# Buffer tags of the second-half MLA latent tiles and the group-0 up-projection weights, and PE ordering of the second set of latent transposes

A Trainium2 kernel in Tile, reviewed for correctness before it was run.

## The reference

~~~python
import jax, jax.numpy as jnp
from jax import lax
import numpy as np
D_MODEL = 1024
BATCH = 1
SEQ = 1024
DEPTH = 1
CHUNK = 64
LEFT_CHUNKS = 8
BAND = (LEFT_CHUNKS + 1) * CHUNK
Q_BLOCK = 128
MLA_HEADS = 8
MLA_Q_RANK = 256
MLA_KV_RANK = 128
MLA_NOPE = 64
MLA_ROPE = 32
MLA_QK = MLA_NOPE + MLA_ROPE
MLA_V = 64
ROPE_THETA = 10000.0
CA_HEADS = 8
CA_HEAD_DIM = 64
REL_CLIP = 128
D_MIX = MLA_HEADS * MLA_V + CA_HEADS * CA_HEAD_DIM
D_IN = MLA_Q_RANK + MLA_KV_RANK + MLA_ROPE + 3 * CA_HEADS * CA_HEAD_DIM
D_FF = 2816
CONV_WIDTH = 3
N_MOD = 6
EPS = 1e-6
NEG_INF = -1e30
kernel_name = "hybrid_mla_chunkband_convffn_adaln"
def rmsnorm(x, g):
    xf = x.astype(jnp.float32)
    y = xf * lax.rsqrt(jnp.mean(xf * xf, axis=-1, keepdims=True) + EPS)
    return (y * g.astype(jnp.float32)).astype(x.dtype)
def modulate(h, shift, scale):
    return h * (1 + scale[:, None, :]) + shift[:, None, :]
def rope(x, positions):
    half = x.shape[-1] // 2
    inv = jnp.power(ROPE_THETA, -jnp.arange(half, dtype=jnp.float32) / half)
    ang = positions.astype(jnp.float32)[..., None] * inv
    cos = jnp.cos(ang)[:, :, None, :]
    sin = jnp.sin(ang)[:, :, None, :]
    xf = x.astype(jnp.float32)
    x1, x2 = xf[..., :half], xf[..., half:]
    out = jnp.concatenate([x1 * cos - x2 * sin, x2 * cos + x1 * sin], axis=-1)
    return out.astype(x.dtype)
def mla_attention(q, k, v):
    B, S, H, Dq = q.shape
    nqb = S // Q_BLOCK
    scale = Dq ** -0.5
    key_chunk = jnp.arange(S) // CHUNK
    qb = q.reshape(B, nqb, Q_BLOCK, H, Dq).swapaxes(0, 1)
    def block(args):
        qi, i = args
        s = jnp.einsum('bqhd,bkhd->bhqk', qi, k,
                       preferred_element_type=jnp.float32) * scale
        q_chunk = (i * Q_BLOCK + jnp.arange(Q_BLOCK)) // CHUNK
        mask = key_chunk[None, :] <= q_chunk[:, None]
        s = jnp.where(mask[None, None], s, NEG_INF)
        p = jax.nn.softmax(s, axis=-1).astype(v.dtype)
        return jnp.einsum('bhqk,bkhd->bqhd', p, v)
    o = lax.map(block, (qb, jnp.arange(nqb)))
    return o.swapaxes(0, 1).reshape(B, S, H * v.shape[-1])
def chunk_attention(q, k, v, rel_bias):
    B, S, H, D = q.shape
    nc = S // CHUNK
    pad = LEFT_CHUNKS * CHUNK
    scale = D ** -0.5
    k_pad = jnp.pad(k, ((0, 0), (pad, 0), (0, 0), (0, 0)))
    v_pad = jnp.pad(v, ((0, 0), (pad, 0), (0, 0), (0, 0)))
    qi = jnp.arange(CHUNK)
    kj = jnp.arange(BAND)
    rel = (pad + qi[:, None]) - kj[None, :]
    bias = rel_bias[:, jnp.clip(rel, -REL_CLIP, REL_CLIP) + REL_CLIP].astype(jnp.float32)
    qc = q.reshape(B, nc, CHUNK, H, D).swapaxes(0, 1)
    def one_chunk(args):
        qch, ci = args
        kb = lax.dynamic_slice_in_dim(k_pad, ci * CHUNK, BAND, axis=1)
        vb = lax.dynamic_slice_in_dim(v_pad, ci * CHUNK, BAND, axis=1)
        s = jnp.einsum('bqhd,bkhd->bhqk', qch, kb,
                       preferred_element_type=jnp.float32) * scale + bias[None]
        valid = kj >= (LEFT_CHUNKS - ci) * CHUNK
        s = jnp.where(valid[None, None, None, :], s, NEG_INF)
        p = jax.nn.softmax(s, axis=-1).astype(vb.dtype)
        return jnp.einsum('bhqk,bkhd->bqhd', p, vb)
    o = lax.map(one_chunk, (qc, jnp.arange(nc)))
    return o.swapaxes(0, 1).reshape(B, S, H * D)
def causal_dwconv(u, w, b):
    S = u.shape[1]
    up = jnp.pad(u, ((0, 0), (CONV_WIDTH - 1, 0), (0, 0)))
    out = up[:, 0:S] * w[0]
    for j in range(1, CONV_WIDTH):
        out = out + up[:, j:j + S] * w[j]
    return out + b
def setup_inputs(seed: int = 0) -> dict:
    key = jax.random.key(seed)
    ks = jax.random.split(key, 24)
    f32 = jnp.float32
    def nrm(k, shape, fan_in):
        return jax.random.normal(k, shape, f32) * (fan_in ** -0.5)
    def gain(k, shape):
        return 1.0 + 0.05 * jax.random.normal(k, shape, f32)
    L = DEPTH
    x = jax.random.normal(ks[0], (BATCH, SEQ, D_MODEL), f32)
    c = jax.random.normal(ks[1], (BATCH, D_MODEL), f32)
    offsets = jax.random.randint(ks[2], (BATCH, 1), 0, 4096, dtype=jnp.int32)
    positions = (offsets + jnp.arange(SEQ, dtype=jnp.int32)[None, :]).astype(jnp.int32)
    return {
        "x": x,
        "c": c,
        "positions": positions,
        "w_ada": nrm(ks[3], (L, D_MODEL, N_MOD * D_MODEL), D_MODEL),
        "b_ada": 0.02 * jax.random.normal(ks[4], (L, N_MOD * D_MODEL), f32),
        "g_attn_norm": gain(ks[5], (L, D_MODEL)),
        "w_in": nrm(ks[6], (L, D_MODEL, D_IN), D_MODEL),
        "g_q_latent": gain(ks[7], (L, MLA_Q_RANK)),
        "g_kv_latent": gain(ks[8], (L, MLA_KV_RANK)),
        "w_q_up": nrm(ks[9], (L, MLA_Q_RANK, MLA_HEADS * MLA_QK), MLA_Q_RANK),
        "w_kv_up": nrm(ks[10], (L, MLA_KV_RANK, MLA_HEADS * (MLA_NOPE + MLA_V)), MLA_KV_RANK),
        "g_mla_q": gain(ks[11], (L, MLA_QK)),
        "g_mla_k": gain(ks[12], (L, MLA_QK)),
        "g_ca_q": gain(ks[13], (L, CA_HEAD_DIM)),
        "g_ca_k": gain(ks[14], (L, CA_HEAD_DIM)),
        "rel_bias": 0.5 * jax.random.normal(ks[15], (L, CA_HEADS, 2 * REL_CLIP + 1), f32),
        "w_out": nrm(ks[16], (L, D_MIX, D_MODEL), D_MIX),
        "g_mlp_norm": gain(ks[17], (L, D_MODEL)),
        "w_up": nrm(ks[18], (L, D_MODEL, 2 * D_FF), D_MODEL),
        "conv_w": nrm(ks[19], (L, CONV_WIDTH, 2 * D_FF), CONV_WIDTH),
        "conv_b": 0.02 * jax.random.normal(ks[20], (L, 2 * D_FF), f32),
        "w_down": nrm(ks[21], (L, D_FF, D_MODEL), D_FF),
    }
def reference(x, c, positions, w_ada, b_ada, g_attn_norm, w_in, g_q_latent, g_kv_latent,
              w_q_up, w_kv_up, g_mla_q, g_mla_k, g_ca_q, g_ca_k, rel_bias, w_out,
              g_mlp_norm, w_up, conv_w, conv_b, w_down):
    B, S, _ = x.shape
    split_pts = [MLA_Q_RANK, MLA_Q_RANK + MLA_KV_RANK, MLA_Q_RANK + MLA_KV_RANK + MLA_ROPE]
    for l in range(DEPTH):
        mod = jnp.dot(jax.nn.silu(c), w_ada[l]) + b_ada[l]
        sh_a, sc_a, g_a, sh_m, sc_m, g_m = jnp.split(mod, N_MOD, axis=-1)
        h = modulate(rmsnorm(x, g_attn_norm[l]), sh_a, sc_a)
        proj = jnp.dot(h, w_in[l])
        q_lat, kv_lat, k_rope, ca_qkv = jnp.split(proj, split_pts, axis=-1)
        q = jnp.dot(rmsnorm(q_lat, g_q_latent[l]), w_q_up[l]).reshape(B, S, MLA_HEADS, MLA_QK)
        kv = jnp.dot(rmsnorm(kv_lat, g_kv_latent[l]), w_kv_up[l]).reshape(B, S, MLA_HEADS, MLA_NOPE + MLA_V)
        k_nope, v = kv[..., :MLA_NOPE], kv[..., MLA_NOPE:]
        k = jnp.concatenate(
            [k_nope, jnp.broadcast_to(k_rope[:, :, None, :], (B, S, MLA_HEADS, MLA_ROPE))], axis=-1)
        q = rmsnorm(q, g_mla_q[l])
        k = rmsnorm(k, g_mla_k[l])
        q = jnp.concatenate([q[..., :MLA_NOPE], rope(q[..., MLA_NOPE:], positions)], axis=-1)
        k = jnp.concatenate([k[..., :MLA_NOPE], rope(k[..., MLA_NOPE:], positions)], axis=-1)
        o_mla = mla_attention(q, k, v)
        ca = ca_qkv.reshape(B, S, 3, CA_HEADS, CA_HEAD_DIM)
        cq = rmsnorm(ca[:, :, 0], g_ca_q[l])
        ck = rmsnorm(ca[:, :, 1], g_ca_k[l])
        cv = ca[:, :, 2]
        o_ca = chunk_attention(cq, ck, cv, rel_bias[l])
        mixed = jnp.dot(jnp.concatenate([o_mla, o_ca], axis=-1), w_out[l])
        x = x + g_a[:, None, :] * mixed
        h = modulate(rmsnorm(x, g_mlp_norm[l]), sh_m, sc_m)
        u = causal_dwconv(jnp.dot(h, w_up[l]), conv_w[l], conv_b[l])
        gate, val = jnp.split(u, 2, axis=-1)
        x = x + g_m[:, None, :] * jnp.dot(jax.nn.silu(gate) * val, w_down[l])
    return x
_drawn_inputs = setup_inputs
def setup_inputs(seed=0):
    import zlib
    import numpy as np
    out = dict(_drawn_inputs(seed))
    spreads = {}
    factors = {'g_attn_norm': 8.0,
     'g_q_latent': 8.0,
     'g_kv_latent': 5.771,
     'g_mla_q': 8.0,
     'g_mla_k': 8.0,
     'g_ca_q': 8.0,
     'g_ca_k': 8.0,
     'conv_b': 18.254,
     'g_mlp_norm': 6.295}
    for name, (base, spread) in spreads.items():
        noise = np.random.default_rng([zlib.crc32(name.encode()), seed]).standard_normal(out[name].shape)
        drawn = base * np.exp(spread * noise) if base else spread * noise
        out[name] = __import__('jax').numpy.asarray(drawn.astype(out[name].dtype))
    for name, factor in factors.items():
        out[name] = (out[name] * factor).astype(out[name].dtype)
    return out
~~~

## The kernel before

This version passed the check below.

Parts that the change does not touch are left out, as marked.

~~~python
import contextlib
import math
from contextlib import ExitStack
import numpy as np
import concourse.bacc as bacc
import concourse.bass as bass
import concourse.tile as tile
from concourse import mybir
from concourse.bass_utils import run_bass_kernel_spmd
from concourse.masks import make_identity
F32 = mybir.dt.float32
F32R = mybir.dt.float32r
F16 = mybir.dt.float16
BF16 = mybir.dt.bfloat16
I32 = mybir.dt.int32
AF = mybir.ActivationFunctionType
ALU = mybir.AluOpType
AX = mybir.AxisListType
PSUM = bass.MemoryType.PSUM
MUL, ADD, SUB, MIN, MAX = ALU.mult, ALU.add, ALU.subtract, ALU.min, ALU.max
P = 128
D = 1024
S = 1024
NT = S // P
ND = D // P
FF = 2816
NF = FF // P
EPS = 1e-6
BIG = 1e30
MASK = 2.0 ** 100
QR, KVR, ROPE, NOPE, VD = 256, 128, 32, 64, 64
QK = NOPE + ROPE
HD = 64
NM = QR + KVR + ROPE
GRP = 2
GSTEP, LAG = 2, 4
NPRE = 10
DEPTH = 3
OFF_S, OFF_P, OFF_V = 400, 200, 200
P_BUFS, HL_BUFS, TB = 3, 4, 1
MODE_C = "1111"
MODE_M = "1111"
PSCALE, VSCALE = 2.0 ** 15, 2.0 ** 14
R_CA, R_MLA = 1.9, 0.5
C_C, C_GA, C_GM, C_B, C_GQL, C_GKL = 0, 8, 16, 24, 72, 74
C_CAQ, C_CAK, C_MQ, C_MK = 75, 76, 77, 78
C_INV, C_RQ, C_RK = 79, 95, 127
C_RB = 159
C_CV = 167
NC_PACK = C_CV + 44 * 4
TWO_PI = 2.0 * math.pi
MAGIC = 12582912.0
def _grid(x, q):
    return round(x / q) * q
def layer_kernel(ctx, tc, I, out):
    nc = tc.nc
    pe, act, dve, pool, sp = nc.tensor, nc.scalar, nc.vector, nc.gpsimd, nc.sync
    def f32(ap):
        return ap.bitcast(F32)
# ... lines 60 to 70 left out
    cst = ctx.enter_context(tc.tile_pool(name="cst", bufs=1))
    dram = ctx.enter_context(tc.tile_pool(name="dram", bufs=1, space=bass.MemoryType.DRAM))
    oT_d = dram.tile([ND, P, S], F32, name="oT_d")
    part_d = dram.tile([NT, P, D], F32, name="part_d")
    ga_d = dram.tile([P, D], F32, name="ga_d")
    x1_d = dram.tile([NT, P, D], F32, name="x1_d")
    g_d = dram.tile([7, NF // 2, P, 512], F32, name="g_d")
    pk = cst.tile([P, C_CV], F32, name="pk")
    sp.dma_start(pk[:], I["pack"][:, :C_CV])
    pos_i = cst.tile([P, NT], I32, name="pos_i")
    ident = cst.tile([P, P], F32, name="ident")
    make_identity(nc, ident)
    ones = cst.tile([P, P], F32, name="ones")
    pool.memset(ones[:], 1.0)
    nhalf = cst.tile([P, 1], F32, name="nhalf")
    pool.memset(nhalf[:], -0.5)
    modT = cst.tile([P, 4, ND], F32, name="modT")
    cs = cst.tile([P, ND], F32, name="cs")
    act.activation(cs[:], pk[:, C_C:C_C + ND], AF.Silu)
    gk_ca = cst.tile([P, 1], F32, name="gk_ca")
    dve.scalar_tensor_tensor(gk_ca[:], pk[:, C_CAQ:C_CAQ + 1], -(HD ** -0.5),
                             pk[:, C_CAK:C_CAK + 1], op0=MUL, op1=MUL)
    gk_m = cst.tile([P, 1], F32, name="gk_m")
# ... lines 94 to 101 left out
    right = tc.tile_pool(name="hw", bufs=1, side="right")
    hw = right.__enter__()
    att_pg = tc.tile_pool(name="apg", bufs=1, side="left")
    apg = att_pg.__enter__()
    tabq = apg.tile([P, NT, 64], F32, name="tabq")
    tabk = apg.tile([P, NT, 64], F32, name="tabk")
    kr = apg.tile([P, NT, ROPE], F32, name="kr")
    ssr = cst.tile([P, NT], F32, name="ssr")
    psA = tc.tile_pool(name="psA", bufs=1, space=PSUM)
    ps = psA.__enter__()
    startp = tc.tile_pool(name="start", bufs=1, side="left")
    st = startp.__enter__()
    def rtile(name, shape=(P, 512), dt=F32):
        return apg.tile(list(shape), dt, name=name, tag="R", bufs=4)
    def qtile(name):
        return apg.tile([P, 512], F32, name=name, tag="sq", bufs=2)
    def atile(name):
        return apg.tile([P, 512], F32, name=name, tag="A", bufs=4)
    def pgtile(shape, dt, name):
        return apg.tile(shape, dt, name=name, tag="pg", bufs=6)
    def gemm3(pt, pairs, start=True, stop=True):
        n = len(pairs)
        for i, (sh, sl, mh, ml) in enumerate(pairs):
            pe.matmul(pt, sh, mh, start=(start and i == 0), stop=False)
            pe.matmul(pt, sh, ml, start=False, stop=False)
            last = pe.matmul(pt, sl, mh, start=False, stop=(stop and i == n - 1))
        anchor["pe"] = last.ins
    trail = []
    def gemm3_f(pt, pairs, step=GSTEP):
        n, w = len(pairs), pt.shape[-1]
        for i0 in range(0, n, step):
            part = pairs[i0:i0 + step]
            if len(trail) > LAG:
                with tc.issue_after(trail[-1 - LAG]):
                    gemm3(pt, part, i0 == 0, i0 + step >= n)
            else:
# ... lines 138 to 144 left out
    def load_steps(tiles, name, src, ncol, he="a", ssw=None):
        for k in range(ND):
            if ncol <= 256:
                w = hw.tile([P, 2, 256], F32R, name=f"{name}s{k}", tag="ws", bufs=16)
                hi, lo = w[:, 0, :ncol], w[:, 1, :ncol]
            else:
                wh = hw.tile([P, 512], F32R, name=f"{name}h{k}", tag="ws", bufs=16)
                wl = hw.tile([P, 512], F32R, name=f"{name}l{k}", tag="ws", bufs=16)
                hi, lo = wh[:, :ncol], wl[:, :ncol]
            for c0 in range(0, ncol, 256):
                c = slice(c0, min(c0 + 256, ncol))
                raw = hw.tile([P, 256], F32, name=f"{name}r{k}_{c0}", tag="wr", bufs=3)
# ... lines 157 to 167 left out
    def load_ada(dd, c):
        w = st.tile([P, 2, 512], F32, name=f"adaw_{dd}_{c}", tag="wa", bufs=5)
# ... lines 170 to 174 left out
    ssx = cst.tile([P, NT], F32, name="ssx")
    rx = cst.tile([P, NT], F32, name="rx")
    for t in range(NT):
        xt = pgtile([P, D], F32, f"x{t}") if t < 4 else st.tile([P, D], F32, name=f"x{t}", tag="x", bufs=4)
        sp.dma_start(xt[:], I["x"][t * P:(t + 1) * P, :])
        xs.append(xt)
    for t in range(NT):
        xt = xs[t]
        junk = st.tile([P, D], mybir.dt.bfloat16, name=f"xj{t}", tag="hv", bufs=2)
# ... lines 184 to 186 left out
    def mod_transpose(src, k, h, row, pspool, psum_tag, pb, hpool, tag, tmp, nbuf, veng, leng):
        pt = pspool.tile([P, 512], F32, name=f"ht_ps{row}_{k}_{h}", tag=psum_tag, bufs=pb)
        for j in range(4):
            pe.transpose(pt[:, j * P:(j + 1) * P], src(j), ident[:])
        pg = hpool.tile([P, 2, 512], F32R, name=f"hT{row}_{k}_{h}", tag=tag, bufs=nbuf)
        a, b = modT[:, row, k:k + 1], modT[:, row + 1, k:k + 1]
        anchor["act"] = act.activation(pg[:, 0], pt[:], AF.Identity, scale=a, bias=b).ins
        v = tmp.tile([P, 512], F32, name=f"hv{row}_{k}_{h}", tag="hv", bufs=2)
# ... lines 195 to 203 left out
    qk0 = [ps.tile([P, 1024], F32, name=f"qk0_{i}", tag="S", bufs=2) for i in range(2)]
    accs = {}
    ssw0 = cst.tile([P, ND], F32, name="ssw0")
    wv0, wv0r = [], []
    def wv0_load():
        with tc.issue_after(anchor["ada"]):
            for k in range(ND):
                r = st.tile([P, 256], F32, name=f"wv0_r{k}", tag="wvr", bufs=8)
                anchor["sp"] = sp.dma_start(r[:], I["w_v"][0][:, k, :]).ins
                wv0r.append(r)
    def wv0_split(k):
        w = hw.tile([P, 2, 256], F32R, name=f"wv0_s{k}", tag="ws", bufs=16)
        junk = st.tile([P, 512], F32, name=f"wv0_j{k}", tag="wvj", bufs=1)
        with tc.issue_after(anchor["lov"]), tc.issue_after(anchor["lop"]):
            hi_of("v", w[:, 0], wv0r[k][:])
            lo_of("p", w[:, 1], wv0r[k][:], w[:, 0])
# ... lines 220 to 222 left out
    def ada_pair(dd):
        acc = rtile(f"adacc_{dd}")
        for k in range(ND):
            w = wada[dd, k // 2][:, k % 2]
# ... lines 227 to 232 left out
    for d in range(ND):
# ... lines 234 to 240 left out
        pt = ps.tile([P, 512], F32, name=f"p_ada{d}", tag="mm", bufs=2)
        for i in range(2):
            c0 = half * 256 + i * P
            pe.matmul(pt[:, i:i + 1], accs[dd][:, c0:c0 + P], ones[:, 0:1], start=True, stop=True)
        tmp = cst.tile([P, 1], F32, name=f"adat{d}", tag="adat", bufs=2)
        dve.tensor_scalar(tmp[:], pt[:, 0:1], pk[:, C_B + 8 + d:C_B + 9 + d], 1.0, op0=ADD, op1=ADD)
# ... lines 247 to 260 left out
    att = tc.tile_pool(name="att", bufs=1, side="left", reuse_waits="tile")
    at = att.__enter__()
    vscale = {}
    def pow2_scale(nm, ssw, b2, n, fac):
        t = cst.tile([P, 3, ND], F32, name=f"vs{nm}")
        dve.tensor_tensor(t[:, 0, :n], ssw, b2, op=MUL)
        pt = ps.tile([P, 512], F32, name=f"vsp{nm}", tag="mm", bufs=2)
        pe.matmul(pt[:, :n], ones[:], t[:, 0, :n], start=True, stop=True)
        dve.tensor_reduce(t[:, 1, 0:1], pt[:, :n], axis=AX.X, op=ADD)
        dve.tensor_scalar(t[:, 1, 0:1], t[:, 1, 0:1], fac, 1e-30, op0=MUL, op1=ADD)
        pool.tensor_tensor(t[:, 1, 1:2], t[:, 1, 0:1], nhalf[:], op=ALU.pow)
        ab = cst.tile([P, 2], F32, name=f"vab{nm}")
# ... lines 273 to 279 left out
    hb = cst.tile([P, ND], F32, name="hb")
    dve.tensor_tensor(hb[:], modT[:, 1, :], modT[:, 1, :], op=MUL)
    hb2 = cst.tile([P, ND], F32, name="hb2")
    dve.tensor_tensor(hb2[:], modT[:, 0, :], modT[:, 0, :], op=MUL)
    dve.scalar_tensor_tensor(hb[:], hb[:], 1.0 / D, hb2[:], op0=MUL, op1=ADD)
    gb2 = cst.tile([P, 1], F32, name="gb2")
    dve.tensor_tensor(gb2[:], pk[:, C_GKL:C_GKL + 1], pk[:, C_GKL:C_GKL + 1], op=MUL)
    def qk_norm(src_psum, nm, qn, j0, eng=pool):
        raw = rtile(f"raw{nm}")
        act.activation(raw[:], src_psum, AF.Copy)
        sq = qtile(f"sq{nm}")
        anchor["act"] = act.activation(sq[:], raw[:], AF.Square).ins
        ss = cst.tile([P, 8], F32, name=f"ss{nm}", tag="ss", bufs=4)
        r = cst.tile([P, 8], F32, name=f"r{nm}", tag="rr", bufs=4)
# ... lines 294 to 306 left out
    def coming(key):
        if key not in ahead:
# ... lines 309 to 313 left out
            else:
                ssw = cst.tile([P, ND], F32, name=f"ssw{key[1]}")
# ... lines 316 to 318 left out
    def one_ahead(key):
        g, tiles, _ = coming(key)
        if len(tiles) < (4 if key == "m" else ND):
            with tc.issue_after(anchor["act"]):
                next(g)
    def weights(key):
        g, tiles, ssw = coming(key)
        with tc.issue_after(anchor["act"]):
            for _ in g:
                pass
        return tiles, ssw
    def f_qk(p):
        with tc.issue_after(r_last):
            w, _ = weights(f"qk{p}")
        for h in range(2):
            qns[p, h] = pgtile([P, 4, 256], F32, f"qn{p}_{h}")
        for t in range(0, NT, 2):
            pt = ps.tile([P, 512], F32, name=f"ipq{p}_{t}", tag="mm", bufs=2)
            yield from proj2(pt, t, w, 256)
            qk_norm(pt[:], f"{p}_{t}", qns[p, t // 4], t % 4)
    def f_v(pp):
        w, ssw = weights(f"v{pp}") if pp else (wv0, ssw0)
        for t in range(0, NT, 2):
            h, j = divmod(t, 4)
            if t == 0:
                for i in range(2):
                    vts[2 * pp + i] = apg.tile([P, NT, 2, 2, 64], F16, name=f"v{2 * pp + i}", tag="v16", bufs=3)
            pt = ps.tile([P, 512], F32, name=f"ipv{pp}_{t}", tag="mm", bufs=2)
# ... lines 347 to 360 left out
    ex = cst.tile([P, 1], F32, name="ex")
    with tc.issue_after(anchor["act"]):
        act.activation(ex[:], nhalf[:], AF.Exp)
    def f_ada():
        steps = [(m, n, k) for m in (2, 3, 4) for n in range(2) for k in range(ND)]
        wt = {}
        def load(i):
            if i < len(steps):
                m, n, k = steps[i]
                wt[i] = atile(f"aw{m}_{n}_{k}")
                c0 = m * D + n * 512
                with tc.issue_after(anchor["sp"]):
                    sp.dma_start(wt[i][:], I["w_ada"][k * P:(k + 1) * P, c0:c0 + 512])
        for i in range(2):
# ... lines 375 to 377 left out
        for i, (m, n, k) in enumerate(steps):
            if k == 0:
                acc = atile(f"aacc{m}_{n}")
            load(i + 2)
            with tc.issue_after(anchor["dve"]):
                if k == 0:
                    dve.tensor_scalar(acc[:], wt[i][:], cs[:, 0:1], None, op0=MUL)
# ... lines 385 to 390 left out
            pt = ps.tile([P, 512], F32, name=f"p_ada{m}_{n}", tag="mm", bufs=2)
# ... lines 392 to 396 left out
            else:
                for j in range(4):
                    pe.matmul(pt[:, j:j + 1], acc[:, j * P:(j + 1) * P], ones[:, 0:1], start=True, stop=True)
                act.activation(modT[:, 3 if m == 3 else 2, 4 * n:4 * n + 4], pt[:, 0:4], AF.Copy)
            yield 0
# ... lines 402 to 405 left out
    def gate_bcast(pt, acc, c0, w, alloc):
        br = alloc(f"brow{c0}")
        sp.dma_start(br[0:1, :w], I["b_ada"][:, c0:c0 + w])
        dve.tensor_tensor(acc[0:1, :w], acc[0:1, :w], br[0:1, :w], op=ADD)
        pe.matmul(pt, ones[:], acc[:, :w], start=True, stop=True)
    latT, lat = {}, {}
    def rope_apply(o, x, tab, t, nh, tmp, eng=pool):
# ... lines 413 to 418 left out
        eng.tensor_tensor(o[:, :, 0:16], a[:, :, 0:16], b[:, :, 16:32], op=SUB)
        eng.tensor_tensor(o[:, :, 16:32], a[:, :, 16:32], b[:, :, 0:16], op=ADD)
    def f_m():
        for _ in rope[0]:
            pass
        w, _ = weights("m")
        for t in range(NT):
            h, j = divmod(t, 4)
            sl = slice(j * P, (j + 1) * P)
            pt = ps.tile([P, 512], F32, name=f"mp_{t}", tag="mm", bufs=2)
            yield from gemm3_f(pt[:, :NM], [(hT[k, h][:, 0, sl], hT[k, h][:, 1, sl]) + w[k] for k in range(ND)])
            raw = rtile(f"lat_{t}")
            act.activation(raw[:, :NM], pt[:, :NM], AF.Copy)
            sq = qtile(f"msq_{t}")
            ss = cst.tile([P, 2], F32, name=f"mss_{t}", tag="ss", bufs=4)
            r = cst.tile([P, 2], F32, name=f"mr_{t}", tag="rr", bufs=4)
            act.activation(sq[:, :QR], raw[:, :QR], AF.Square, accum_out=ss[:, 0:1])
            act.activation(sq[:, QR:QR + KVR], raw[:, QR:QR + KVR], AF.Square, accum_out=ss[:, 1:2])
            act.activation(sq[:, QR + KVR:NM], raw[:, QR + KVR:NM], AF.Square, accum_out=ssr[:, t:t + 1])
            pool.tensor_scalar(ss[:, 0:1], ss[:, 0:1], 1.0 / QR, EPS, op0=MUL, op1=ADD)
            rsqrt_mean(r[:], ss[:], KVR, cols=slice(1, 2))
            pool.tensor_scalar(raw[:, :QR], raw[:, :QR], r[:, 0:1], 1.0, op0=MUL, op1=MUL)
            pool.tensor_scalar(raw[:, QR:QR + KVR], raw[:, QR:QR + KVR], r[:, 1:2], 1.0, op0=MUL, op1=MUL)
            rope_apply(kr[:, t:t + 1, :], raw[:, QR + KVR:NM].unsqueeze(1), tabk, t, 1, raw[:, NM:NM + 64])
            lat[t] = raw
            if t == 5:
                up_raw(0, atile)
            if t == 3:
                yield from lat_pages(0)
    def lat_pages(h):
        for b in range(3):
            ptt = ps.tile([P, 512], F32, name=f"lt_ps{h}_{b}", tag="T", bufs=TB)
            for jj in range(4):
                pe.transpose(ptt[:, jj * P:(jj + 1) * P], lat[4 * h + jj][:, b * P:(b + 1) * P], ident[:])
            pg = pgtile([P, 2, 512], F32R, f"latT{h}_{b}")
            gain = pk[:, C_GQL + b:C_GQL + b + 1]
            act.activation(pg[:, 0], ptt[:], AF.Copy, scale=gain)
            dve.scalar_tensor_tensor(pg[:, 1], ptt[:], gain, f32(pg[:, 0]), op0=MUL, op1=SUB)
            latT[b, h] = pg
            yield 436
    def rope_tables():
# ... lines 460 to 485 left out
        pf = cst.tile([P, NT], F32, name="pf")
# ... lines 487 to 528 left out
    G = {}
    def g4(shape, dt, name):
        return G["4"].tile(shape, dt, name=name, tag="G4", bufs=8)
    def g3(shape, dt, name):
        return G["3"].tile(shape, dt, name=name, tag="G3", bufs=16)
    mq, mk, mv = {}, {}, {}
    upraw, wo_n0, oca_in = {}, [], {}
    def up_raw(gr, alloc):
        rs = [alloc(f"wqr{gr}_{k}") for k in range(2)] + [alloc(f"wkr{gr}")]
        for k in range(2):
# ... lines 539 to 541 left out
    def up_scale(gr):
        raw = upraw[gr][2]
        ssw = cst.tile([P, 1], F32, name=f"sswm{gr}")
# ... lines 545 to 548 left out
    def f_up(gr):
        if gr == 0:
            right.__exit__(None, None, None)
            for i in "4v3":
                G["cm" + i] = tc.tile_pool(name="gp" + i, bufs=1, side="right", reuse_waits="tile")
# ... lines 554 to 565 left out
        if gr == 0:
            up_scale(gr)
            second = lat_pages(1)
        sc = vscale["m", gr][0]
        for t in range(NT):
            h, j = divmod(t, 4)
            sl = slice(j * P, (j + 1) * P)
            if gr == 0 and t == NT - 3:
                up_raw(1, atile)
                up_scale(1)
            if gr == 1 and 2 <= t < 6:
# ... lines 577 to 580 left out
            if t % 2 == 0:
                mq[gr, t // 2] = g3([P, 2, 4, QK], F32, f"qn{gr}_{t}")
                mk[gr, t // 2] = g3([P, 2, 4, QK], F32, f"kn{gr}_{t}")
                mv[gr, t // 2] = G["v"].tile([P, 2, 4, 2, 64], F16, name=f"vt{gr}_{t}", tag="Gv", bufs=8)
            pt = ps.tile([P, 512], F32, name=f"qu{gr}_{t}", tag="mm", bufs=2)
            yield from gemm3_f(pt[:], [(latT[k, h][:, 0, sl], latT[k, h][:, 1, sl], wq[k][:, 0], wq[k][:, 1])
                                for k in range(2)])
            rq = rtile(f"uqr{gr}_{t}")
            act.activation(rq[:], pt[:], AF.Copy)
            rq4 = rq[:].rearrange("p (a b) -> p a b", a=4)
            sq = qtile(f"usq{gr}_{t}")
            act.activation(sq[:, :384].rearrange("p (a b) -> p a b", a=4), rq4[:, :, :QK], AF.Square)
            ss = cst.tile([P, 8], F32, name=f"uss{gr}_{t}", tag="ss", bufs=4)
            r = cst.tile([P, 8], F32, name=f"ur{gr}_{t}", tag="rr", bufs=4)
            dve.tensor_reduce(ss[:, 0:4], sq[:, :384].rearrange("p (a b) -> p a b", a=4), axis=AX.X, op=ADD)
            dve.tensor_tensor(rq4[:, :, NOPE:], rq4[:, :, NOPE:],
                              tabq[:, t:t + 1, :].to_broadcast([P, 4, 64]), op=MUL)
            dve.tensor_tensor(rq4[:, :, NOPE:QK], rq4[:, :, NOPE:QK], rq4[:, :, QK:], op=ADD)
            pt = ps.tile([P, 512], F32, name=f"ku{gr}_{t}", tag="mm", bufs=2)
            yield from gemm3_f(pt[:], [(latT[2, h][:, 0, sl], latT[2, h][:, 1, sl], wk[:, 0], wk[:, 1])])
            if gr == 0 and t < 3:
                yield next(second)
            p4 = pt[:].rearrange("p (a b) -> p a b", a=4)
            raw = rtile(f"kraw{gr}_{t}", (P, 516))
            r3 = raw[:, :256].rearrange("p (a b) -> p a b", a=4)
            act.activation(r3, p4[:, :, 0:NOPE], AF.Copy)
            s3 = raw[:, 256:516].rearrange("p (a b) -> p a b", a=4)
            act.activation(s3[:, :, NOPE], ssr[:, t:t + 1].to_broadcast([P, 4]), AF.Copy)
            act.activation(s3[:, :, :NOPE], r3, AF.Square)
            dve.tensor_reduce(ss[:, 4:8], s3, axis=AX.X, op=ADD)
            rsqrt_mean(r[:], ss[:], QK)
            v_t = mv[gr, t // 2][:, t % 2]
            act.activation(v_t[:, :, 0, :], p4[:, :, NOPE:], AF.Copy, scale=sc)
# ... lines 614 to 620 left out
    def load_wo(k0, n, he, le, nk=4):
        ws = []
        for k in range(k0, k0 + nk):
            raw = atile(f"wor{k}_{n}")
            sl = slice(n * 512, (n + 1) * 512)
            sp.dma_start(raw[:], I["w_out"][k * P:(k + 1) * P, sl])
            w = g4([P, 2, 512], F32R, f"wo{k}_{n}")
            hi_of(he, w[:, 0], raw[:])
            with tc.issue_after(anchor["hll"]) if le == "v" else contextlib.nullcontext():
                lo_of(le, w[:, 1], raw[:], w[:, 0])
            ws.append(w)
        return ws
    def oca_fetch(t):
        oca_in[t] = rtile(f"cl{t}", (P, 4, P), F32R)
        sp.dma_start(f32(oca_in[t][:]), oT_d[4:8, :, t * P:(t + 1) * P].rearrange("k p t -> p k t"))
    def oca_split(t):
        lo, hi = oca_in[t], rtile(f"ch{t}", (P, 4, P), F32R)
        hi_of("a", hi[:], f32(lo[:]))
        lo_of("p", lo[:], f32(lo[:]), hi[:])
        oca_in[t] = hi, lo
    def f_oca():
        ws = [wo_n0, load_wo(4, 1, "a", "p")]
        for t in range(NT):
# ... lines 644 to 648 left out
            for n in range(2):
                pt = ps.tile([P, 512], F32, name=f"oc{t}_{n}", tag="mm", bufs=2)
# ... lines 651 to 654 left out
    qfix = [[at.tile([P, 512], F32R, name=f"qp{g}{o}") for o in range(2)] for g in range(2)]
    kfix = [at.tile([P, 2, 512], F32R, name=f"kp{n}") for n in range(3)]
    MROW = slice(QK, QK + NT)
    def mask_rows(page, g, second, value):
        v = page[MROW].rearrange("p (t h c) -> p t h c", t=4, h=2)
        pool.memset(f32(v[:, :, 1 - second]), 0.0)
        pool.tensor_scalar(v[:, :, second], ident[MROW, QK + 4 * g:QK + 4 * g + 4].unsqueeze(2).to_broadcast([NT, 4, 64]),
                           value, 0.0, op0=MUL, op1=ADD)
    def page_psum(src, name, rows, tag="T"):
        pt = ps.tile([P, 512], F32, name=f"{name}_ps", tag=tag, bufs=TB)
        with tc.issue_after(first[0]):
            for j in range(4):
                pe.transpose(pt[:rows, j * P:(j + 1) * P], src(j), ident[:])
        return pt
    masked = set()
# ... lines 670 to 703 left out
    class Unit:
# ... lines 705 to 708 left out
        def scores(u, i):
# ... lines 710 to 714 left out
            rsum = cst.tile([P, 1], F32, name=f"rs{nm}", tag="rsum", bufs=4)
            ri = cst.tile([P, 1], F32, name=f"ri{nm}", tag="ri", bufs=4)
            with tc.high_priority(offset=OFF_S):
                s = ps.tile([P, 1024], F32, name=f"s{nm}", tag="S", bufs=2)
# ... lines 719 to 725 left out
                if u.band:
                    qh, ql = qpg
                    for x, a in enumerate((qh[u.odd], ql[u.odd])):
                        for c, ko, w, kh in segs:
                            last = pe.matmul(s[:, c:c + w], a[:, q], kpgs[kh][:, u.odd, ko:ko + w],
                                             start=(x == 0), stop=(x == 1))
                else:
                    for a in range(2):
                        for c, ko, w, kh in segs:
                            for b in range(2 - a):
                                rr = slice(0, QK if a or b else QK + NT)
                                last = pe.matmul(s[:, c:c + w], qpg[a][rr, q], kpgs[kh][rr, b, ko:ko + w],
                                                 start=(a == 0 and b == 0), stop=(a == 1))
                trail.append(last.ins)
                sv = s[:, c0:c0 + n]
                m = cst.tile([P, 1], F32, name=f"m{nm}", tag="m", bufs=4)
                if u.band:
# ... lines 743 to 745 left out
                    if n > 256:
                        m0 = cst.tile([P, 1], F32, name=f"m0{nm}", tag="m0", bufs=4)
# ... lines 748 to 753 left out
                else:
                    anchor["dve"] = dve.tensor_reduce(m[:], sv, axis=AX.X, op=MIN).ins
                    if u is units[-1] and i == 7:
                        with tc.issue_after(anchor["dve"]):
                            for f in late:
                                f()
                short = n <= (640 if u.band else 512)
                pieces = [(0, n)] if short else [(0, 512), (512, n)]
                if n <= 640:
                    pr = at.tile([P, 640], F32, name=f"P{nm}", tag="P", bufs=P_BUFS)
# ... lines 764 to 766 left out
            with tc.high_priority(offset=OFF_P):
# ... lines 768 to 771 left out
                else:
                    rp, post = cst.tile([P, 1], F32, name=f"rp{nm}", tag="rp", bufs=4), PSCALE
                    act.activation(rp[:], ri[:], AF.Copy, scale=PSCALE)
                for x, (p0, p1) in enumerate(pieces):
                    w = p1 - p0
                    cnt[0] += 1
                    if not u.band and cnt[0] % 4 == 0:
                        hl = apg.tile([P, 1024], F16, name=f"hl{nm}_{x}", tag="v16", bufs=3)
                    else:
                        hl = at.tile([P, 1280], F16, name=f"hl{nm}_{x}", tag="HL", bufs=HL_BUFS)
# ... lines 782 to 799 left out
                    if i % 2 == 0:
                        pair[0] += 1
                        if u.band or pair[0] % 2:
                            tt = at.tile([P, 20, P], F16, name=f"PT{nm}_{x}", tag="PT", bufs=2)
                        else:
                            tt = apg.tile([P, 16, P], F16, name=f"PT{nm}_{x}", tag="v16", bufs=3)
# ... lines 806 to 812 left out
                    else:
                        with tc.issue_after(anchor["om"]) if u is units[-1] and i == 7 else contextlib.nullcontext():
                            anchor["sp"] = turn().ins
                    for j in range(w // P):
                        where.setdefault(lo + p0 // P + j, []).append((b0 + j, b0 + j + w // P, i % 2))
            return sum(3 * max(107, w / 2.4) for _, _, w, _ in segs)
        def values(u, i):
            if i % 4 == 1:
                u.pv = ps.tile([P, 512], F32, name=f"pv{u.nm}_{u.g}", tag="pv", bufs=1)
# ... lines 822 to 835 left out
            with tc.high_priority(offset=OFF_V):
                for x, (_, j, c, w, mov) in enumerate(todo):
                    dst = u.pv[:, c:c + w]
                    if w > P:
                        dst = dst.rearrange("p (a b) -> p a b", a=2)
                    last = pe.matmul(dst, u.vst(j), mov, start=(x == 0), stop=(x == len(todo) - 1),
                                     skip_group_check=True)
                trail.append(last.ins)
                if i % 4 == 3:
                    final = u is units[-1]
                    dst = rtile(f"o{u.nm}_{u.g}") if final else \
                        at.tile([P, 512], F32, name=f"o{u.nm}_{u.g}", tag="o", bufs=1)
# ... lines 848 to 856 left out
    qlow = [at.tile([P, 512], F32R, name=f"qlow{n}") for n in range(3)]
# ... lines 858 to 865 left out
    def load_bias(hd):
        b = apg.tile([P, 256], F32, name=f"bias{hd}", tag="bias", bufs=3)
        with tc.issue_after(anchor["sp"]):
            sp.dma_start(b[:], I["bias"][hd])
        biases[hd] = b
# ... lines 871 to 915 left out
    def fill_step():
        while fillers:
            key, gen = fillers[0]
            try:
                c = next(gen)
            except StopIteration:
                done.add(key)
# ... lines 923 to 928 left out
            if key == "qk1":
                if rope[0] is None:
                    rope[0] = rope_tables()
                with tc.issue_after(anchor["dve"]):
                    next(rope[0], None)
            if key not in ("v0", "up0", "up1", "oca"):
                nside[0] += c
                while nside[0] > 1700:
                    nside[0] -= 1700
                    next(side[0], None)
            return c
        return None
# ... lines 941 to 947 left out
    def pace(cost, ratio):
        debt[0] += cost * ratio
        while debt[0] > 0:
# ... lines 951 to 954 left out
            debt[0] -= c
    with tc.issue_after(anchor["pe"]):
        for _ in range(NPRE):
            fill_step()
    first = [anchor["pe"]]
    units = [ca_unit(p, g, o) for p in range(4) for g in range(2) for o in range(2)]
    units += [mla_unit(gr, hh, g) for gr in range(2) for hh in range(4) for g in range(2)]
# ... lines 962 to 987 left out
    mlp0 = tc.tile_pool(name="mlp0", bufs=1, side="right", reuse_waits="tile")
    mp = {"a": mlp0.__enter__()}
    MB = {"raw": 4, "w2": 2, "s": 7, "ws": 5, "c": 2, "u": 3}
    goo = tc.tile_pool(name="go", bufs=1, side="right", reuse_waits="tile")
    go = goo.__enter__()
    oh, ol, ox = {}, {}, {}
    def o_load(t):
        ol[t] = go.tile([P, 4, P], F32R, name=f"ol{t}", tag="ol", bufs=4)
        oh[t] = go.tile([P, 4, P], F32R, name=f"oh{t}", tag="oh", bufs=4)
# ... lines 997 to 1003 left out
    def queue(eng, f, *a, **k):
        if eng in queued:
            with tc.issue_after(queued[eng]):
                r = f(*a, **k)
        else:
# ... lines 1009 to 1012 left out
    for t in range(4):
        o_load(t)
    with tc.issue_after(anchor["ol"]):
        held[0]()
    att.__exit__(None, None, None)
    att_pg.__exit__(None, None, None)
    psA.__exit__(None, None, None)
    gbp = tc.tile_pool(name="gB", bufs=1, side="right", reuse_waits="tile")
    gb = gbp.__enter__()
    xpool = tc.tile_pool(name="xp", bufs=1, side="left", reuse_waits="tile")
    xp = xpool.__enter__()
    psB = tc.tile_pool(name="psB", bufs=1, space=PSUM, reuse_waits="tile")
    ps2 = psB.__enter__()
    gmbc = xp.tile([P, D], F32, name="gmbc")
    hpl = tc.tile_pool(name="h2p", bufs=1, side="left", reuse_waits="tile")
    h2p = hpl.__enter__()
    tbp = tc.tile_pool(name="tb", bufs=1, side="left", reuse_waits="tile")
    tb = tbp.__enter__()
    B, v0, hpools = {}, {}, {}
    def mod_T(k, h):
        pt = ps2.tile([P, 512], F32, name=f"ht_ps2_{k}_{h}", tag="hT", bufs=2)
        for j in range(4):
            anchor["tr"] = pe.transpose(pt[:, j * P:(j + 1) * P], xn2[4 * h + j][:, k * P:(k + 1) * P], ident[:]).ins
        v = tb.tile([P, 512], F32, name=f"hv2_{k}_{h}", tag="v", bufs=13)
        act.activation(v[:], pt[:], AF.Identity, scale=modT[:, 2, k:k + 1], bias=modT[:, 3, k:k + 1])
        return v
    def bpage(nm, k, v, le):
        pg = hpools[(nm, k)] if (nm, k) in hpools else h2p.tile([P, 2, 512], F32R, name=f"{nm}_{k}")
# ... lines 1041 to 1046 left out
    ss2 = cst.tile([P, NT], F32, name="ss2")
    r2 = cst.tile([P, NT], F32, name="r2")
    xn2 = {}
    cvp = xp.tile([P, NC_PACK - C_CV], F32, name="cvp")
    gabc = gb.tile([P, D], F32, name="gabc")
    def mt(tag, shape, name, dt=F32):
        return mp["a" if tag in ("raw", "w2", "ws") else "b"].tile(list(shape), dt, name=name, tag=tag, bufs=MB[tag])
# ... lines 1054 to 1063 left out
    def product(pt, w, b, add=False, ks=range(4), skip=False, late=False):
        skip = skip or add
        if late:
            for k in ks:
                for x in range(2):
                    pe.matmul(pt, w[:, 0, k * P:(k + 1) * P], B[b, k][:, x], start=(k == 0 and x == 0), stop=False)
            for k in ks:
                last = pe.matmul(pt, w[:, 1, k * P:(k + 1) * P], B[b, k][:, 0], start=False, stop=(k == 3))
            return last.ins
        for k in ks:
            sh, sl = w[:, 0, k * P:(k + 1) * P], w[:, 1, k * P:(k + 1) * P]
            pg = B[b, k]
            pe.matmul(pt, sh, pg[:, 0], start=(k == 0 and not add), stop=False, skip_group_check=skip)
            pe.matmul(pt, sh, pg[:, 1], start=False, stop=False, skip_group_check=skip)
            last = pe.matmul(pt, sl, pg[:, 0], start=False, stop=(k == 3), skip_group_check=skip)
        return last.ins
    def ff_raw(j):
        raw = []
        for i in range(2):
            r = mt("raw", [P, D], f"wu{i}_{j}")
            with tc.issue_after(anchor["wu"]):
                anchor["wu"] = sp.dma_start(r[:], I["w_up"][i * NF + j].rearrange("p k m -> p (k m)")).ins
            raw.append(r)
# ... lines 1087 to 1104 left out
    op_ = {t: gb.tile([P, D], F32, name=f"pa{t}", tag="pa", bufs=4) for t in range(4)}
    def x_load(t):
        if t > 3:
            op_[t] = gb.tile([P, D], F32, name=f"pa{t}", tag="pa", bufs=4)
        with contextlib.nullcontext() if t == 0 else tc.issue_after(anchor["wu"]):
            sp.dma_start(op_[t][:], part_d[t])
        if t == 0:
            sp.dma_start(gabc[:], ga_d[:])
        if t not in ox:
            ox[t] = tb.tile([P, D], F32, name=f"x1_{t}", tag="x1", bufs=8)
        with tc.issue_after(anchor["ol"]):
            anchor["wu"] = sp.dma_start(ox[t][:], I["x"][t * P:(t + 1) * P, :]).ins
    sq = {}
# ... lines 1118 to 1124 left out
    def first_page(k):
        with tc.issue_after(sq[5 + k // 4 + k // 6]):
            v0[k] = mod_T(k, 0)
            bpage("b11" if k < 4 else "b21", k % 4, v0[k], "q")
    ox[7] = tb.tile([P, D], F32, name="x1_7", tag="x1", bufs=8)
    s3 = gb.tile([P, 512], F32, name="ws3_1")
    for t in range(3):
        x_load(t)
    for t in range(NT):
        pt = ps2.tile([P, 1024], F32, name=f"op{t}", tag="op", bufs=3)
        for n in range(2):
            if t == NT - 1:
                with tc.issue_after(anchor["pe"]):
                    first_page(2 * n)
                    first_page(2 * n + 1)
            with tc.issue_after(anchor["tr"]) if t == NT - 1 else contextlib.nullcontext():
                gemm3(pt[:, n * 512:(n + 1) * 512],
                      [(oh[t][:, k], ol[t][:, k], wo[n][k][:, 0], wo[n][k][:, 1]) for k in range(4)])
# ... lines 1143 to 1173 left out
    for k in (6, 7):
        first_page(k)
    with tc.issue_after(sq[7]):
        wa1 = split(a11, "wa1", "w2", le="d")
        wb1 = split(a12, "wb1", "w2", le="d")
# ... lines 1179 to 1183 left out
    bp2 = tc.tile_pool(name="bp2", bufs=1, side="right", reuse_waits="tile")
    bp2_ = bp2.__enter__()
    for nm in ("t3", "t2", "t1", "t4", "b22"):
        for k in range(4):
            al = g4 if nm in ("t3", "t2") else lambda sh, dt, n: bp2_.tile(sh, dt, name=n)
            hpools[nm, k] = al([P, 2, 512], F32R, f"{nm}_{k}")
    cps = [ps2.tile([P, 1024], F32, name=f"c0_{q}", tag="op", bufs=3) for q in "gv"]
# ... lines 1191 to 1194 left out
    for k in range(4):
        hpools["b12", k] = tb.tile([P, 2, 512], F32R, name=f"b12_{k}", tag="x1", bufs=8)
# ... lines 1197 to 1221 left out
    mlp = tc.tile_pool(name="mlp", bufs=1, side="right", reuse_waits="tile")
# ... lines 1223 to 1228 left out
    psC = tc.tile_pool(name="psC", bufs=1, space=PSUM, reuse_waits="tile")
    ps3 = psC.__enter__()
    def bank(tag, name, n=1):
        return ps3.tile([P, n * 512], F32, name=name, tag=tag, bufs=2 if tag == "p1" else 1)
# ... lines 1233 to 1266 left out
    NK = NF // 2
# ... lines 1268 to 1270 left out
    def sptile(nm):
        nsp[0] += 1
        if nsp[0] <= 8 or nsp[0] % 5:
            return E["p"].tile([P, 2, 2, 512], F32R, name=nm, tag="sp", bufs=4)
        return E["dl"].tile([P, 2, 2, 512], F32R, name=nm, tag="sq", bufs=1)
# ... lines 1276 to 1286 left out
    def early():
        hpl.__exit__(None, None, None)
        E["cm"] = tc.tile_pool(name="de", bufs=1, side="left", reuse_waits="tile")
# ... lines 1290 to 1318 left out
    def ff_tile(j, cur):
# ... lines 1320 to 1329 left out
        if j:
            with tc.issue_after(p3_last[0]):
                product(p1[:], wb, "b21", add=True)
            act.activation(c[:, 0], p1[:], AF.Copy)
# ... lines 1334 to 1354 left out
        if j == 1:
            gated(0, *first_u)
        with contextlib.nullcontext() if j else tc.issue_after(anchor["c3"]):
            ug, uv = conv(cg, j), conv(cv, NF + j)
        if j == 0:
# ... lines 1360 to 1366 left out
    for j in range(NF):
        cur = ff_tile(j, cur)
        if j >= 2:
            next(gr_gen, None)
    psC.__exit__(None, None, None)
    mlp.__exit__(None, None, None)
# ... lines 1373 to 1375 left out
    dlp = tc.tile_pool(name="dl", bufs=1, side="left", reuse_waits="tile")
    E["dl"] = dl = dlp.__enter__()
    drp = tc.tile_pool(name="dr", bufs=1, side="right", reuse_waits="tile")
    dr = drp.__enter__()
    psD = tc.tile_pool(name="psD", bufs=1, space=PSUM, reuse_waits="tile")
    ps4 = psD.__enter__()
    R = [None] * 4 + [dr.tile([P, 5, 512], F32, name=f"dnr{i}") for i in range(4, NK)]
    R[3] = dr.tile([P, 5, 512], F32, name="dnr3")
    R[:3] = [dl.tile([P, 5, 512], F32, name=f"dnr{i}") for i in range(3)]
    tail = {}
    def inorder(eng, f, *a, **k):
        if eng in tail:
            with tc.issue_after(tail[eng]):
                r = f(*a, **k)
        else:
# ... lines 1391 to 1395 left out
    def two(n, name):
        banks[n] = ps4.tile([P, 2, 512], F32, name=name, tag=n, bufs=1)
# ... lines 1398 to 1405 left out
    def mm3(bk, t, w, start, stop, add):
        pt = banks[f"{bk}{t // 2}"][:, t % 2]
        sh, sl = w[:, 0, 1, t * P:(t + 1) * P], w[:, 1, 1, t * P:(t + 1) * P]
        pe.matmul(pt, sh, w[:, 0, 0], start=start, stop=False, skip_group_check=add)
        pe.matmul(pt, sh, w[:, 1, 0], start=False, stop=False, skip_group_check=add)
        pe.matmul(pt, sl, w[:, 0, 0], start=False, stop=stop, skip_group_check=add)
    def stage(nm, bk, b, kind, add=False, wq=None, extra=None, todo=(), group=0):
        todo = list(todo)
# ... lines 1414 to 1444 left out
    def quad(nm):
        return dl.tile([P, 4, 512], F32, name=nm, tag=nm, bufs=1)
    def pair(nm):
        return dl.tile([P, 2, 512], F32, name=nm, tag="o", bufs=4)
# ... lines 1449 to 1500 left out
    for t in range(4):
        o = dl.tile([P, 512], F32, name=f"oe{t}", tag="oe", bufs=3)
# ... lines 1503 to 1510 left out
def _inputs(a):
# ... lines 1512 to 1527 left out
    pack = np.concatenate([
        cols(a["c"][0]), cols(f("g_attn_norm")), cols(f("g_mlp_norm")), cols(f("b_ada")),
        cols(f("g_q_latent")), cols(f("g_kv_latent")),
        np.tile(f("g_ca_q"), 2)[:, None], np.tile(f("g_ca_k"), 2)[:, None],
# ... lines 1532 to 1556 left out
def build(arrays):
    nc = bacc.Bacc("TRN2", target_bir_lowering=False, num_devices=1, dynamic_dma_scratch_size=1024)
    I = {k: nc.dram_tensor(k, v.shape, mybir.dt.from_np(v.dtype), kind="ExternalInput").ap()
         for k, v in arrays.items()}
    out = nc.dram_tensor("out_0_dram", (S, D), F32, kind="ExternalOutput").ap()
# ... lines 1562 to 1571 left out
~~~

## The change

The latent rows of token tiles 4 to 7 used to hold all four "R" slots until their transposes had run inside `f_up(0)`, while the up-projection there also needs "R" tiles. The change puts those rows in the "A" tag, which the adaLN side work should have finished with, and loads the raw group-0 up-projection weights into "R" instead. The up-projection's `uqr` and `kraw` tiles then no longer wait for the transposes. Each of the three transpose groups is therefore queued on the tensor engine behind the key up-projection of its own trip, keeping it out of the way of the first matmuls.

~~~diff
--- before.py
+++ after.py
@@ -426,9 +426,9 @@
             h, j = divmod(t, 4)
             sl = slice(j * P, (j + 1) * P)
             pt = ps.tile([P, 512], F32, name=f"mp_{t}", tag="mm", bufs=2)
             yield from gemm3_f(pt[:, :NM], [(hT[k, h][:, 0, sl], hT[k, h][:, 1, sl]) + w[k] for k in range(ND)])
-            raw = rtile(f"lat_{t}")
+            raw = atile(f"lat_{t}") if h else rtile(f"lat_{t}")
             act.activation(raw[:, :NM], pt[:, :NM], AF.Copy)
             sq = qtile(f"msq_{t}")
             ss = cst.tile([P, 2], F32, name=f"mss_{t}", tag="ss", bufs=4)
             r = cst.tile([P, 2], F32, name=f"mr_{t}", tag="rr", bufs=4)
@@ -441,9 +441,9 @@
             pool.tensor_scalar(raw[:, QR:QR + KVR], raw[:, QR:QR + KVR], r[:, 1:2], 1.0, op0=MUL, op1=MUL)
             rope_apply(kr[:, t:t + 1, :], raw[:, QR + KVR:NM].unsqueeze(1), tabk, t, 1, raw[:, NM:NM + 64])
             lat[t] = raw
             if t == 5:
-                up_raw(0, atile)
+                up_raw(0, rtile)
             if t == 3:
                 yield from lat_pages(0)
     def lat_pages(h):
         for b in range(3):
@@ -598,9 +598,11 @@
             dve.tensor_tensor(rq4[:, :, NOPE:QK], rq4[:, :, NOPE:QK], rq4[:, :, QK:], op=ADD)
             pt = ps.tile([P, 512], F32, name=f"ku{gr}_{t}", tag="mm", bufs=2)
             yield from gemm3_f(pt[:], [(latT[2, h][:, 0, sl], latT[2, h][:, 1, sl], wk[:, 0], wk[:, 1])])
             if gr == 0 and t < 3:
-                yield next(second)
+                with tc.issue_after(anchor["pe"]):
+                    c = next(second)
+                yield c
             p4 = pt[:].rearrange("p (a b) -> p a b", a=4)
             raw = rtile(f"kraw{gr}_{t}", (P, 516))
             r3 = raw[:, :256].rearrange("p (a b) -> p a b", a=4)
             act.activation(r3, p4[:, :, 0:NOPE], AF.Copy)
~~~

## The check

The check is the build for the chip, then a run in the instruction-level simulator with its race detector on. The run must end, and the outputs must be finite and agree with the reference within bounds. The ways it can end:

A. it passes
B. a data race: two accesses to the same memory (SBUF, PSUM or DRAM) that nothing orders, a PSUM bank conflict among them
C. a semaphore race: a wait that different increments can meet, or an increment or clear that is not ordered with a wait and can change what the wait sees
D. deadlock or hang: instructions wait on each other for ever, whether the build finds the cycle, the simulator stops, or the run times out
E. NaN or inf turns up in an output or on the way
F. wrong values: finite, but they differ from the reference by more than the check allows
G. a read of memory that was never written or still holds another tile's data, or an access out of bounds
H. the build refuses the kernel: no space, an operand or instruction that the hardware rules do not allow, or a check of the builder such as low-precision accumulation
I. the chip stops the program with an error

## The review, before the run

The kernel leaves semaphores to Tile. The change moves tiles between two existing tags and adds PE ordering edges. The main risk is a slot deadlock at build time. A useful test is whether the code, run strictly in written order, ever needs more live tiles than a tag has slots. If it never does, edges that point only forward in the code cannot close a cycle.

**R tag (4 slots).**
- `lat_0..3` take all four and are last read by `lat_pages(0)` at `t == 3`.
- At `t == 5`, `up_raw(0, rtile)` takes three. These must be split into `wq` and `wk` before the `f_up(0)` loop, since trip 0 multiplies with them. `up_scale(0)` also reads its raw tile before the loop.
- Inside the loop, only `uqr` and `kraw` of one trip are live, two at a time. `uqr0_0` can take the fourth slot, and `kraw0_0` a released weight slot.
- The old version had `lat_4..7` live in all four slots when `uqr0_0` was first written. It worked only because the transposes could be scheduled early.

**The new edge.**
- `with tc.issue_after(anchor["pe"])` puts block b's transposes behind the last `ku0_b` matmul.
- `ku0_2` needs an "mm" slot (2 bufs), so `uqr0_0`, `kraw0_0`, `uqr0_1` and `kraw0_1` must already be written.
- With the old tags this would be a cycle: `uqr0_0` waits for `lat_4`, which waits for block 2, which waits for `ku0_2`, which waits for `uqr0_0`. The tag swap removes the first link, so the two halves of the change belong together.
- `ku0_0..2` read `latT[2, 0]`, the first half. `latT[*, 1]` is first needed at `t == 4`, after all three `next(second)` calls.
- The context closes before `yield c`, so it does not leak onto unit instructions.

**A tag (4 slots), the least trusted place.**
- `lat_4..7` now hold every slot from `f_m` until block 2 in `f_up(0)`. If `f_ada` were still running, its live `aacc` plus later `aw` tiles would deadlock against `lat_7`.
- `f_ada` has 3·2·8 = 48 steps, and is resumed once per 1700 of filler cost, skipping `v0`, `up0`, `up1` and `oca`.
- If `gemm3_f` charges 3·max(107, w/2.4) per K tile, `qk1..3` and `v1` cost 64·321 ≈ 20.5 µs each, about 82.2 µs together. That gives 48 resumes of `f_ada` before `m`.
- The rest of the generator would then run in the trips of `m`. Trips 0 to 3 add about 16.6 µs, or about ten more resumes.
- The old version held three A slots from `t == 5` to `f_up(0)`. An accumulator plus an `aw` tile would not have fitted then, so the pass confirms `f_ada` ends about there or earlier.
- The next A users are the three `up_raw(1, atile)` tiles at `t == 5` of `f_up(0)`. They come after `lat_4..7` lose their last reader at `t == 2`.

**Other tags.**
- "T" (1 slot): each `ptt` is drained by ACT and DVE in the same step, as before.
- "pg" (6 slots): the order of first writes is unchanged.
- "mm": `qu` and `ku` are drained within their trip.
- Edges from `trail[-1 - LAG]` point to earlier code.

**Shapes and contents.** `atile` is [P, 512] fp32. The latent uses 416 columns plus 64 scratch, so 480. `lat_pages` reads columns 0 to 383, all written. `rtile(name)` defaults to [P, 512], the shape `atile` gave `up_raw`. The pool does not grow, because "R" is already sized by the 516-column `kraw`.

**Races and numerics.** Slot reuse is ordered by Tile's releases after all accessors. No arithmetic, dtype or accumulation flag changes.

Chances: A 89%, B 1%, C 1%, D 6%, E 0.5%, F 0.5%, G 1%, H 1%, I 0%.

Forecast: A

## The result

The version passed the check.

## An earlier try

An earlier version of this change deadlocked:

~~~text
DeadlockException: Deadlock detected!
Tile uqr0_0_4584 (needed by I-4585, InstActivation from kernel.py::589) is waiting for a slot of tag 'R' of pool 'apg' (bufs=4); all of that tag's slots are held by lat_4_4242, lat_5_4340, lat_6_4422, lat_7_4505.
Tile qu0_1_4617 (needed by I-4618, InstMatmult from kernel.py::125) is waiting for a slot of tag 'mm' of pool 'psA' (bufs=2); all of that tag's slots are held by ku0_0_4593, qu0_0_4561.
Tile wo6_0_5181 (needed by I-5182, InstActivation from kernel.py::64) is waiting for a slot of tag 'G4' of pool 'gp4' (bufs=8); all of that tag's slots are held by wk0_4538, wk1_4915, wo4_0_5087, wo5_0_5144, wq0_0_4532, wq0_1_4535, wq1_0_4909, wq1_1_4912.
Tile wor5_1_5333 (needed by I-5334, InstDMACopy from kernel.py::628) is waiting for a slot of tag 'A' of pool 'apg' (bufs=4); all of that tag's slots are held by wkr1_4789, wor4_1_5328, wor6_0_5179, wor7_0_5219.
If the tiles on a line above must be live at the same time, raise bufs= for their tag or give some of them another tag.
  line 1570, in kernel: nc = build(arrays)
  line 1564, in build: with tile.TileContext(nc, schedule_with_timeline_sim=True) as tc, ExitStack() as ctx:
~~~

From that version to this one:

~~~diff
--- before.py
+++ after.py
@@ -421,34 +421,34 @@
     def f_m():
         for _ in rope[0]:
             pass
         w, _ = weights("m")
         for t in range(NT):
             h, j = divmod(t, 4)
             sl = slice(j * P, (j + 1) * P)
             pt = ps.tile([P, 512], F32, name=f"mp_{t}", tag="mm", bufs=2)
             yield from gemm3_f(pt[:, :NM], [(hT[k, h][:, 0, sl], hT[k, h][:, 1, sl]) + w[k] for k in range(ND)])
-            raw = rtile(f"lat_{t}")
+            raw = atile(f"lat_{t}") if h else rtile(f"lat_{t}")
             act.activation(raw[:, :NM], pt[:, :NM], AF.Copy)
             sq = qtile(f"msq_{t}")
             ss = cst.tile([P, 2], F32, name=f"mss_{t}", tag="ss", bufs=4)
             r = cst.tile([P, 2], F32, name=f"mr_{t}", tag="rr", bufs=4)
             act.activation(sq[:, :QR], raw[:, :QR], AF.Square, accum_out=ss[:, 0:1])
             act.activation(sq[:, QR:QR + KVR], raw[:, QR:QR + KVR], AF.Square, accum_out=ss[:, 1:2])
             act.activation(sq[:, QR + KVR:NM], raw[:, QR + KVR:NM], AF.Square, accum_out=ssr[:, t:t + 1])
             pool.tensor_scalar(ss[:, 0:1], ss[:, 0:1], 1.0 / QR, EPS, op0=MUL, op1=ADD)
             rsqrt_mean(r[:], ss[:], KVR, cols=slice(1, 2))
             pool.tensor_scalar(raw[:, :QR], raw[:, :QR], r[:, 0:1], 1.0, op0=MUL, op1=MUL)
             pool.tensor_scalar(raw[:, QR:QR + KVR], raw[:, QR:QR + KVR], r[:, 1:2], 1.0, op0=MUL, op1=MUL)
             rope_apply(kr[:, t:t + 1, :], raw[:, QR + KVR:NM].unsqueeze(1), tabk, t, 1, raw[:, NM:NM + 64])
             lat[t] = raw
             if t == 5:
-                up_raw(0, atile)
+                up_raw(0, rtile)
             if t == 3:
                 yield from lat_pages(0)
     def lat_pages(h):
         for b in range(3):
             ptt = ps.tile([P, 512], F32, name=f"lt_ps{h}_{b}", tag="T", bufs=TB)
             for jj in range(4):
                 pe.transpose(ptt[:, jj * P:(jj + 1) * P], lat[4 * h + jj][:, b * P:(b + 1) * P], ident[:])
             pg = pgtile([P, 2, 512], F32R, f"latT{h}_{b}")
             gain = pk[:, C_GQL + b:C_GQL + b + 1]
~~~

## Which parts matter

Each of these was run through the same check:

- the change without its part at lines 430 to 430 (from `raw = rtile(f"lat_{t}")`) of the kernel before: deadlocked ("DeadlockException: Deadlock detected! / Tile lat_7_4505 (needed by I-4506, InstActivation from kernel.py::431) is waiting for a slot of tag 'R' of pool 'apg' (bufs=4); all of that tag's slots are held by lat_4_4242, lat_5_4340, lat_6_4422, wkr0_4359. / Tile wo6_0_5181 (needed by I-5182, InstActivation from kernel.py::64) is waiting for a slot of tag 'G4' of pool 'gp4' (bufs=8); all of that tag's slots are held by wk0_4538, wk1_4915, wo4_0_5087, wo5_0_5144, wq0_0_4532, wq0_1_4535, wq1_0_4909, wq1_1_4912.")
- the change without its part at lines 445 to 445 (from `up_raw(0, atile)`) of the kernel before: deadlocked ("DeadlockException: Deadlock detected! / Tile lat_7_4505 (needed by I-4506, InstActivation from kernel.py::431) is waiting for a slot of tag 'A' of pool 'apg' (bufs=4); all of that tag's slots are held by lat_4_4242, lat_5_4340, lat_6_4422, wkr0_4359. / If the tiles on a line above must be live at the same time, raise bufs= for their tag or give some of them another tag.")
- the change without its part at lines 602 to 602 (from `yield next(second)`) of the kernel before: passed the check

## Why

**The swap of tags.** With edges that point only forward in the code, it is enough that, counted in code order, each tag can hold every tile still waiting for its last reader.
- "R": `lat_0` to `lat_3` lose their last reader in `lat_pages(0)` at `t == 3`. `up_raw(0, rtile)` at `t == 5` then brings three tiles into four slots.
- "A": `raw = atile(f"lat_{t}") if h else rtile(f"lat_{t}")` puts `lat_4` to `lat_7` in all four slots. They stay until the third block of `lat_pages(1)`. The next "A" tiles visible in that stretch come from `up_raw(1, atile)` at trip 5 of `f_up(0)`, later in code.

**Half a swap.** Each tag line was run without the other, with the edge kept, and both runs deadlocked. Either way one tag gets four latents and three weight tiles, seven for four slots.

In both messages `lat_7` waits while `lat_4`, `lat_5`, `lat_6` and `wkr0` hold. All four holders precede `lat_7` in code order. The latents cannot leave: all three blocks of `lat_pages(1)` read them, and every block also transposes `lat_7` into the one "T" slot, so the first block cannot pass that slot on to the next. The last reader of `wkr0` is later, in `f_up(0)`. Neither message lists `wqr0_0` or `wqr0_1`. `lat_6` comes after them in code and has its slot, so they had been written and already released.

**The edge.** `with tc.issue_after(anchor["pe"]):` queues each block of transposes behind the key up-projection of its own trip. The earlier try was the edge without the swap, and it deadlocked.
- In code order, `lat_4` to `lat_7` hold "R" before `uqr0_0` in trip 0 of `f_up(0)` asks for a slot. They leave only after the blocks of trips 0, 1 and 2.
- The block of trip 1 waits for `ku0_1`. That comes after `qu0_1` in "mm", and `qu0_1` waits for a slot held by `qu0_0` or `ku0_0`.
- `qu0_0` is read by `act.activation(rq[:], pt[:], AF.Copy)`, which writes `uqr0_0`. That closes the cycle. `ku0_0` leaves through `kraw0_0`, later still in the same tag.

The G4 and A lines of that message name later tiles and look like followers of this stall.

The version before has the same five "R" claims in code order, yet passed. Its transposes had no PE edge, so they could run ahead and free the latents. In this version `uqr` and `kraw` no longer need any of `lat_4` to `lat_7` to leave.

The edge can be left out: that run passed. So the edge needs the swap, and the swap does not need the edge.

A slip close by, not run: moving a block behind `ku0_4` or later with the same call. `qu0_4` and `ku0_4` look up `latT[k, 1]`, which those blocks fill, so a page would not exist yet when its reader is traced.

**adaLN tiles in "A".** A live `aacc` with `aw` tiles still to come would collide with four latents. The pass shows that this did not happen. In the run that kept `up_raw(0, atile)`, no `aacc` or `aw` tile held an "A" slot at the stall.

**Not settled.** How much margin `f_ada` has, since the costs and the choice of side work stand partly in left-out lines. What still kept `wkr0` in its slot. Whether the edge gains time, since no timing is shown.

## On a chip

The slot question is decided when the kernel is built, so a run on a chip would not reopen it. Nothing shown ran on a chip or gives a time, so whether the new order is faster, and whether the unchanged rest of the kernel behaves there, is left open.

## The review in hindsight

The forecast was right. The deciding step was to count each tag in written order and then follow "`uqr0_0` waits for `lat_4`, which waits for block 2, which waits for `ku0_2`, which waits for `uqr0_0`". The earlier try confirms that chain, though it stalls one trip sooner, at `qu0_1`.

Two statements went too far. That "the two halves of the change belong together" holds in one direction only: the run without the edge passed. The pair that cannot be split is the two tag lines.

The second is "An accumulator plus an `aw` tile would not have fitted then, so the pass confirms `f_ada` ends about there or earlier." It assumed that three "A" slots stay taken until `f_up(0)` in schedule order too. Both runs without one tag line show `wqr0_0` and `wqr0_1` released before `lat_7` was written. The old pass was therefore weaker proof about `f_ada` than claimed, and the step estimate beside it rests on an assumed cost. The conclusion stood, but the result decided it.

## What to carry to other kernels

When an ordering edge is added to the last readers of a tile, list what the instruction it waits for needs, PSUM slots included. If one of those needs the slot that the readers would free, the build deadlocks, even where the version without the edge passed because the readers could run ahead. When tiles trade tags, count both tags in code order with each line of the trade left out: here either line alone put seven tiles on four slots. A pass of an older version does not prove that its slots were held as long as code order suggests.
